# A change to a kernel

A Trainium2 kernel in Tile. Each change is traced through the code before it is run; then its result is given, and at the end why.

## The inputs

From the reference program:

~~~python
D_MODEL = 1024
BATCH = 1
SEQ = 2048
DEPTH = 1
PLE_DIM = 256
MIX_WIDTH = D_MODEL
GDN_WIDTH = MIX_WIDTH // 2
HGRN_WIDTH = MIX_WIDTH - GDN_WIDTH
HEAD_DIM = 128
GDN_HEADS = GDN_WIDTH // HEAD_DIM
HGRN_HEADS = HGRN_WIDTH // HEAD_DIM
CONV_WIDTH = 4
GDN_CHUNK = 64
HGRN_CHUNK = 16
D_FF = 4 * D_MODEL
EPS = 1e-6
OFF_GDN_QKV = 0
OFF_GDN_Z = OFF_GDN_QKV + 3 * GDN_WIDTH
OFF_GDN_A = OFF_GDN_Z + GDN_WIDTH
OFF_GDN_B = OFF_GDN_A + GDN_HEADS
OFF_HG_F = OFF_GDN_B + GDN_HEADS
OFF_HG_I = OFF_HG_F + HGRN_WIDTH
OFF_HG_Q = OFF_HG_I + HGRN_WIDTH
OFF_HG_G = OFF_HG_Q + HGRN_WIDTH
IN_COLS = OFF_HG_G + HGRN_WIDTH
kernel_name = 'hymba_gdn_hgrn2_sandwich_ple'
_drawn_inputs = setup_inputs
def setup_inputs(seed: int = 0) -> dict:
    key = jax.random.key(seed)
    ks = jax.random.split(key, 20)
    f32 = jnp.float32
    nrm = lambda k, shape, scale: scale * jax.random.normal(k, shape, f32)
    gain = lambda k, shape: 1.0 + 0.02 * jax.random.normal(k, shape, f32)
    return {
        'x': jax.random.normal(ks[0], (BATCH, SEQ, D_MODEL), f32),
        'p': jax.random.normal(ks[1], (DEPTH, BATCH, SEQ, PLE_DIM), f32),
        'pre_mix_norm': gain(ks[2], (DEPTH, D_MODEL)),
        'w_in': nrm(ks[3], (DEPTH, D_MODEL, IN_COLS), D_MODEL ** -0.5),
        'gdn_conv': nrm(ks[4], (DEPTH, CONV_WIDTH, 3 * GDN_WIDTH), CONV_WIDTH ** -0.5),
        'gdn_a_log': jnp.log(jax.random.uniform(ks[5], (DEPTH, GDN_HEADS), f32, 1.0, 16.0)),
        'gdn_dt_bias': nrm(ks[6], (DEPTH, GDN_HEADS), 0.1),
        'gdn_norm': gain(ks[7], (DEPTH, HEAD_DIM)),
        'hgrn_lb_logits': nrm(ks[8], (DEPTH, HGRN_WIDTH), 1.0),
        'hgrn_norm': gain(ks[9], (DEPTH, HEAD_DIM)),
        'w_out': nrm(ks[10], (DEPTH, MIX_WIDTH, D_MODEL), MIX_WIDTH ** -0.5),
        'post_mix_norm': gain(ks[11], (DEPTH, D_MODEL)),
        'pre_mlp_norm': gain(ks[12], (DEPTH, D_MODEL)),
        'w_mlp_up': nrm(ks[13], (DEPTH, D_MODEL, D_FF), D_MODEL ** -0.5),
        'w_mlp_down': nrm(ks[14], (DEPTH, D_FF, D_MODEL), D_FF ** -0.5),
        'post_mlp_norm': gain(ks[15], (DEPTH, D_MODEL)),
        'w_ple_proj': nrm(ks[16], (DEPTH, PLE_DIM, D_MODEL), PLE_DIM ** -0.5),
        'ple_norm': gain(ks[17], (DEPTH, D_MODEL)),
        'w_ple_gate': nrm(ks[18], (DEPTH, D_MODEL, D_MODEL), D_MODEL ** -0.5),
    }
def setup_inputs(seed=0):
    import zlib
    import numpy as np
    out = dict(_drawn_inputs(seed))
    spreads = {}
    factors = {'gdn_a_log': 4.188,
     'gdn_dt_bias': 8.0,
     'gdn_norm': 21.2,
     'hgrn_norm': 15.867,
     'post_mix_norm': 10.544,
     'pre_mlp_norm': 14.339,
     'post_mlp_norm': 18.501,
     'ple_norm': 36.394}
    for name, (base, spread) in spreads.items():
        noise = np.random.default_rng([zlib.crc32(name.encode()), seed]).standard_normal(out[name].shape)
        drawn = base * np.exp(spread * noise) if base else spread * noise
        out[name] = __import__('jax').numpy.asarray(drawn.astype(out[name].dtype))
    for name, factor in factors.items():
        out[name] = (out[name] * factor).astype(out[name].dtype)
    return out
~~~

## The kernel

This version passes the check below. Parts that the changes do not touch are left out, as marked.

~~~python
from contextlib import ExitStack
from functools import partial
import numpy as np
import concourse.bass as bass
import concourse.tile as tile
from concourse import mybir
from concourse._compat import with_exitstack
F32 = mybir.dt.float32
F32R = mybir.dt.float32r
BF16 = mybir.dt.bfloat16
U32 = mybir.dt.uint32
AF = mybir.ActivationFunctionType
ALU = mybir.AluOpType
AX = mybir.AxisListType
PSUM = bass.MemoryType.PSUM
DRAM = bass.MemoryType.DRAM
P = 128
T = 2048
D = 1024
KD = D // P
QT = 512
NQ = T // QT
NC = QT // P
FF = 4096
PLE = 256
EPS = 1e-6
LEVELS = (1, 2, 4, 8, 16, 32, 64)
SB = 32
NB = P // SB
GR = P // (NC * NB)
GC = SB // GR
R_PREMIX, R_POSTMIX, R_PREMLP, R_POSTMLP, R_PLE = 0, 8, 16, 24, 32
R_GNORM, R_HNORM, R_LB, R_CONV = 40, 41, 42, 46
# ... lines 34 to 39 stand in the diff
OUT_STEPS = (1, 5) + tuple(range(7, 22)) + (29, 31)
OUT_LAST = (1, 5) + tuple(range(6, 19)) + (20, 24)
MLP_STEPS = (1, 7) + tuple(range(9, 27, 2))
AMID_STEPS = (1, 7) + tuple(range(12, 39, 3))
A_STEPS = ((3, 6, 7, 8, 9, 10, 12, 14) + tuple(range(16, 24)) + (24, 26, 28, 30, 32, 34, 36)
           + tuple(o for c in range(38, 54, 4) for o in (c, c + 1.5, c + 2.5))
           + (53, 55, 57, 59, 60, 61, 65, 66))
I_STEPS = (22,)
B_STEPS = (24, 26, 28, 30, 32, 34, 36, 38, 40, 42, 44, 45, 46, 48, 50, 52, 53, 54, 58, 59)
A_AHEAD = (-12, -6)
A_FIRST = (3, 7, 8, 8, 9, 10, 12, 14) + tuple(range(16, 24)) + (24, 26, 29, 32, 34, 36, 37)
A_LAST = (A_STEPS[:16] + (24, 25, 27, 28, 29, 30, 31) + tuple(range(32, 44))
# ... lines 52 to 59 stand in the diff
    c = np.zeros((P, N_CONST, P), np.float32)
    c[:, C_IDENT] = (i == j)
    c[:, C_NEG] = np.where(j <= i, 0.0, -1e30)
    c[:, C_NEG + 1] = np.where((NB - 1 - j // SB) * SB + j % SB <= i, 0.0, -1e30)
    c[:, C_UNIT] = (i % SB == GC * (j % GR) + i // SB)
    for n, s in enumerate(LEVELS):
# ... lines 66 to 72 left out
def trunk(ctx, tc, x, xT, pT, vecs, w_in, w_ab, gdn_a_log, gdn_dt_bias, w_out, w_up, w_down,
          w_ple, w_gate, consts, out):
    nc = tc.nc
    V, S, G, PE = nc.vector, nc.scalar, nc.gpsimd, nc.tensor
    cp = ctx.enter_context(tc.tile_pool(name="cp", bufs=1))
    ra = ctx.enter_context(tc.tile_pool(name="ra", bufs=10))
    wctx = ctx.enter_context(ExitStack())
    wp = wctx.enter_context(tc.tile_pool(name="wp", bufs=3, side="right"))
    st = ctx.enter_context(tc.tile_pool(name="st", bufs=2))
    sm = ctx.enter_context(tc.tile_pool(name="sm", bufs=3))
    dr = ctx.enter_context(tc.tile_pool(name="dr", bufs=1, space=DRAM))
    pm = ctx.enter_context(tc.tile_pool(name="pm", bufs=2, space=PSUM))
    def bank(name, pool=None):
        return (pool or pm).tile([P, QT], F32, tag="ps", name=name)
    def blk(c):
        return slice(c * P, (c + 1) * P)
    mixers = ctx.enter_context(ExitStack())
    pp = mixers.enter_context(tc.tile_pool(name="pp", bufs=3, space=PSUM))
    ph = pp
# ... lines 92 to 98 stand in the diff
    rows = cp.tile([N_ROWS, P], F32, name="rows")
    dec = cp.tile([4, 2], F32, name="dec")
    ident = cst[:, C_IDENT, :]
    negm = cst[:, C_NEG : C_NEG + 2, :]
    unit = cst[:, C_UNIT, :].rearrange("p (g i) -> p g i", i=SB)
    mask = [cst[:, C_MASK + n, : P if n else P // 2] for n in range(len(LEVELS))]
    cols = cp.tile([P, N_ROWS], F32, name="cols")
    ple_w = cp.tile([P, KD], F32, name="ple_w")
    def col(r):
        return cols[:, r : r + 1]
    lg = cols[:, R_LB : R_LB + 4]
    bounds = cp.tile([P, 5, 4], F32, name="bounds")
# ... lines 111 to 119 stand in the diff
        V.reciprocal(lb1, lb)
        V.tensor_tensor(lb, lb, lb1, ALU.mult)
        V.tensor_tensor(lb, lb, lb, ALU.subtract)
        V.tensor_scalar(ha, lb, -0.5, 0.5, ALU.mult, ALU.add)
        V.tensor_scalar(hna, ha, -1.0, None, ALU.mult)
        V.tensor_tensor(hb, lb, ha, ALU.add)
        S.activation(nexpa, dec[:, 0:1], AF.Exp)
        V.tensor_scalar(nexpa, nexpa, -1.0, None, ALU.mult)
    mhalf = cp.tile([P, NC], F32, name="mhalf")
    V.memset(mhalf, -0.5)
    one = cm.tile([P, P], F32, name="one")
    ones = cp.tile([P, P], F32R, name="ones")
    V.memset(one, 1.0)
    V.tensor_copy(ones, one)
    def rsqrt(v):
        G.tensor_tensor(v, v, mhalf, ALU.pow)
    def split(t, eng, raw):
        S.activation(t[:, 0], raw, AF.Copy)
        eng.tensor_tensor(t[:, 1], raw, t[:, 0], ALU.subtract)
    def weights(name, src, k=KD):
        w = wp.tile([P, 2, k, P], F32R, tag="whl", name=f"w_{name}")
        raw = wp.tile([P, k, P], F32, tag="raw", name=f"raw_{name}", bufs=2)
        nc.sync.dma_start(raw, src)
        split(w, G, raw)
# ... lines 144 to 149 left out
    def reload(key, name):
        w = wp.tile([P, 2, KD, P], F32R, tag="whl", name=f"w_{name}")
        nc.sync.dma_start(w.bitcast(F32).rearrange("p h k n -> p (h k n)"), cached[key])
        return w
    def gemm(ps, terms):
        n = len(terms)
        for i, (a, b) in enumerate(terms):
            PE.matmul(ps, a, b, start=i == 0, stop=i == n - 1)
    def project(ps, w, xt):
        terms = []
        for k, xk in enumerate(xt):
            terms += [(w[:, 0, k, :], xk[:, 0, :]), (w[:, 0, k, :], xk[:, 1, :]), (w[:, 1, k, :], xk[:, 0, :])]
        gemm(ps, terms)
    def operand(pool, src, name, scale=None, rsb=None, raw=None, stage=None):
        if raw is None:
            raw = stage.tile([P, QT], F32, tag="ld", name=f"raw_{name}", bufs=2)
            nc.sync.dma_start(raw, src)
        if scale is not None:
            V.scalar_tensor_tensor(raw, raw, scale, rsb, ALU.mult, ALU.mult)
        t = pool.tile([P, 2, QT], F32R, tag="ring", name=name)
        split(t, V, raw)
        return t
    def plain(t):
        return t[:, 1].bitcast(F32)
    def split_in_place(t):
        S.activation(t[:, 0], plain(t), AF.Copy)
        V.tensor_tensor(t[:, 1], plain(t), t[:, 0], ALU.subtract)
    pair, turns = [False], [0]
    def squares(acc, src, k, name, eng=V):
        if acc is None:
            acc = st.tile([P, QT], F32, tag="acc", name=f"acc_{name}", bufs=3)
            S.activation(acc, src, AF.Square)
        else:
            turns[0] += 1
            if pair[0] and turns[0] % 2:
                sq = st.tile([P, QT], F32, tag="late", name=f"sq_{name}_{k}")
            else:
                sq = st.tile([P, QT], F32, tag="sq", name=f"sq_{name}_{k}", bufs=1)
            S.activation(sq, src, AF.Square)
            eng.tensor_tensor(acc, acc, sq, ALU.add)
        return acc
    def spread(m, name):
        rd = dr.tile([1, QT], F32, name=f"rd_{name}")
        nc.sync.dma_start(rd.rearrange("o (p n) -> (o p) n", n=NC), m)
        return rd
    def spread_load(rd, name, pool=None, tag="rsb", bufs=2):
        rsb = (pool or st).tile([P, QT], F32, tag=tag, name=f"rsb_{name}", bufs=bufs)
        nc.sync.dma_start(rsb, rd.broadcast_to([P, QT]))
        return rsb
    def row_norm(acc, scale, eps, name):
        out = []
        for _ in norm_steps(acc, scale, eps, name, out.append):
            pass
        return out[0]
    def tok(q):
        return slice(q * QT, (q + 1) * QT)
    mixd = [[dr.tile([P, QT], F32, name=f"mixd{q}_{k}") for k in range(KD)] for q in range(NQ)]
    h1d = [[dr.tile([P, QT], F32, name=f"h1d{q}_{k}") for k in range(KD)] for q in range(NQ)]
    h2d = [[dr.tile([P, QT], F32, name=f"h2d{q}_{k}") for k in range(KD)] for q in range(NQ)]
    ed = [[dr.tile([P, QT], F32, name=f"ed{q}_{k}") for k in range(KD)] for q in range(NQ)]
    yod = {q: [dr.tile([P, QT], F32, name=f"yod{q}_{d}") for d in range(KD)] for q in (0, 2, 3)}
    ple_r = [None] * NQ
    def norm_steps(acc, scale, eps, name, done, pool=None):
# ... lines 213 to 219 stand in the diff
        S.activation(row, ps[0:1, :], AF.Copy)
        sd = dr.tile([1, QT], F32, name=f"sd_{name}")
        nc.sync.dma_start(sd, row)
        yield
        m = sm.tile([P, NC], F32, tag="m", name=f"m_{name}")
        nc.sync.dma_start(m, sd.rearrange("o (p n) -> (o p) n", n=NC))
        yield
        V.tensor_scalar(m, m, scale, eps, ALU.mult, ALU.add)
        rsqrt(m)
        yield
        rd = dr.tile([1, QT], F32, name=f"rd_{name}")
        nc.sync.dma_start(rd.rearrange("o (p n) -> (o p) n", n=NC), m)
        done(rd)
    def stage_ple(i, name):
        raw = wp.tile([P, KD, P], F32, tag="raw", name=f"raw_{name}", bufs=2)
        nc.sync.dma_start(raw.rearrange("p (d k) n -> p d k n", k=2),
                          w_ple[4 * i : 4 * i + 4].rearrange("d p k n -> p d k n"))
        def ready(eng):
            w = wp.tile([P, 2, KD, P], F32R, tag="whl", name=f"w_{name}")
            for half in range(2):
                sl = slice(half * KD // 2, (half + 1) * KD // 2)
# ... lines 241 to 255 stand in the diff
        return ra if (turn[0] - 1) % 28 < 10 else second[0]
    xin = {}
    def mix_operands(q, lag=0):
        xin[q] = []
        for k in range(KD + lag):
            if k < KD:
                t = next_pool().tile([P, 2, QT], F32R, tag="ring", name=f"mixT{q}_{k}")
                nc.sync.dma_start(plain(t), mixd[q][k])
                xin[q].append(t)
# ... lines 265 to 267 left out
    order = [(int(s[0]), int(s[1])) for s in OUT_ORDER.split()]
    load_of, last_use, tile_of = [], [], []
    for j, (q, d) in enumerate(order):
        recent = [n for n in range(len(tile_of)) if tile_of[n] == d and n in load_of[-SHARE:]]
        if not recent:
            recent = [len(tile_of)]
            tile_of.append(d)
            last_use.append(j)
        load_of.append(recent[0])
# ... lines 277 to 282 left out
    def stage_out(n):
        staged_out[n] = wp.tile([P, KD, P], F32, tag="raw", name=f"raw_out{n}", bufs=2)
        nc.sync.dma_start(staged_out[n], w_out[tile_of[n]])
    def ready_out(n):
        ready[n] = wp.tile([P, 2, KD, P], F32R, tag="whl", name=f"w_out{n}")
        split(ready[n], V, staged_out.pop(n))
    def ready_halves(n):
        ready[n] = wp.tile([P, 2, KD, P], F32R, tag="whl", name=f"w_out{n}")
        raw = staged_out.pop(n)
        for sl in (slice(0, KD // 2), slice(KD // 2, KD)):
            split(ready[n][:, :, sl], V, raw[:, sl])
            yield
    clock, agenda = [0], {}
    def tick():
        for gen in agenda.pop(clock[0], ()):
            next(gen, None)
        clock[0] += 1
    def half():
        for gen in agenda.pop(clock[0] - 0.5, ()):
            next(gen, None)
# ... lines 303 to 368 stand in the diff
        def flat(t):
            return t.rearrange("p a b -> p (a b)")
        def mt(name, tag, bufs=1, shape=(P, NC, P)):
            return mp.tile(list(shape), F32, tag=tag, name=name, bufs=bufs)
        hist = mp.tile([P, 12, 3], F32, name="hist")
# ... lines 374 to 378 left out
        for t in (*um.values(), *part.values(), xt_full):
            G.memset(t, 0.0)
        state = {}
        for h in range(8):
            s0 = mp.tile([P, P], F32, tag=f"S{h}", name=f"S{h}_0", bufs=2)
            G.memset(s0, 0.0)
            state[h] = s0
        def x_scale(q):
            ss2 = sm.tile([P, 2, NC], F32, tag="ss2", name=f"ss2_x{q}")
            rows4 = x[tok(q), :].rearrange("(p c) d -> p c d", c=NC)
            halves, loaded = [(c, a) for c in range(NC) for a in range(2)], []
            for i in range(len(halves) + 1):
                if i < len(halves):
                    c, a = halves[i]
                    t = m2.tile([P, QT], F32, tag="ld", name=f"xs{q}_{c}_{a}", bufs=2)
                    nc.sync.dma_start(t, rows4[:, c, a * QT : (a + 1) * QT])
                    loaded.append(t)
                if i:
                    c, a = halves[i - 1]
                    t = loaded.pop(0)
                    S.activation(t, t, AF.Square, accum_out=ss2[:, a, c : c + 1])
                yield
            ss = sm.tile([P, NC], F32, tag="ss", name=f"ss_x{q}")
            V.tensor_tensor(ss, ss2[:, 0, :], ss2[:, 1, :], ALU.add)
            V.tensor_scalar(ss, ss, 1.0 / D, EPS, ALU.mult, ALU.add)
            rsqrt(ss)
            yield
            x_r[q] = spread(ss, f"x{q}")
        def stage(name, src, k=KD):
            raw = wp.tile([P, k, P], F32, tag="raw", name=f"raw_{name}", bufs=2)
            nc.sync.dma_start(raw, src)
            def ready():
                w = wp.tile([P, 2, k, P], F32R, tag="whl", name=f"w_{name}")
                split(w, V, raw)
# ... lines 413 to 416 left out
        def decays(ps, q):
# ... lines 418 to 427 left out
            for c in range(NC):
                V.tensor_tensor_scan(gb[0:4, blk(c)], one[0:4, :], sp[:, blk(c)], 0.0, ALU.mult, ALU.add)
# ... lines 430 to 437 left out
            ps = bank(f"ps_gb_{q}", ph)
            for c in range(NC):
                PE.transpose(ps[:, c * 36 : (c + 1) * 36], back[:, blk(c // 2)] if c % 2 else gb[:, blk(c)],
                             ident[:36, :36])
# ... lines 442 to 445 left out
        def boundary():
            w = cols[:, R_CONV : R_CONV + 36].rearrange("p (t j) -> p t j", t=3)
            V.tensor_tensor(bound, hist, w[:, 0, :, None].broadcast_to([P, 12, 3]), ALU.mult)
            for tap, n in ((1, 2), (2, 1)):
                t = sm.tile([P, 12, n], F32, tag="bt", name=f"bt{tap}", bufs=1)
                V.tensor_tensor(t, hist[:, :, tap:], w[:, tap, :, None].broadcast_to([P, 12, n]), ALU.mult)
                V.tensor_tensor(bound[:, :, :n], bound[:, :, :n], t, ALU.add)
        def conv_silu(ps, j, name, tag, bufs, back):
            acc = m2.tile([P, QT], F32, tag="tmp", name=f"acc_{name}")
# ... lines 455 to 477 left out
        def turned(src, name, pool=None):
# ... lines 479 to 486 left out
        def finish(q, h, pso, zt, extra, eps, n):
            og = st.tile([P, QT], F32, tag="late", name=f"og_{n}")
            sq = st.tile([P, QT], F32, tag="acc", name=f"osq_{n}", bufs=3)
# ... lines 490 to 496 left out
            rsb = spread_load(rd[0], n)
# ... lines 498 to 506 left out
        def gdn_mixer(q, h, live):
# ... lines 508 to 555 left out
            for c in range(0, NC, 2):
                ps = (of_h if c else of_g).rearrange("p (a b i) -> p a b i", a=2, b=2)
                for b, src in enumerate((kT, qT)):
                    for a in range(2):
                        for g in range(NB)[:: -1 if a else 1]:
                            first = slice(g * SB, P)
                            if a:
                                first = slice((NB - 1 - g) * SB, P) if b else slice(0, (g + 1) * SB)
# ... lines 564 to 588 left out
            xs = mt(f"xs_{n}", "xs", 1, (P, GC, SB))
# ... lines 590 to 619 left out
            xt = mt(f"xt_{n}", "xt", 1, (P, NC, P // 2))
# ... lines 621 to 702 left out
        def fold(dst, src, func, scale=1.0):
# ... lines 704 to 707 left out
        def hgrn_mixer(q, h, live):
# ... lines 709 to 791 left out
            s.append(mp.tile([P, P], F32, tag=f"S{4 + h}", name=f"S_{n}", bufs=2))
# ... lines 793 to 843 left out
        def at(t, gen, offsets):
            for o in offsets:
                agenda.setdefault(t + o, []).append(gen)
# ... lines 847 to 874 left out
        def early_outs():
            for j, (q, d) in enumerate(order):
                for n in range(3, len(tile_of)):
                    if ready_at(n) == j:
                        at(clock[0], ready_halves(n), (0, 1))
# ... lines 880 to 882 left out
                ps, w = bank(f"mmo_{q}_{d}"), ready[load_of[j]]
                for i in range(3 * KD):
                    k, term = i // 3, i % 3
                    PE.matmul(ps, w[:, term // 2, k, :], xin[q][k][:, term % 2, :], start=i == 0, stop=i == 3 * KD - 1)
                    if i % 4 == 3 and i + 1 < 3 * KD:
                        yield
                        while i > KD and held_y:
                            nc.sync.dma_start(*held_y.pop())
                y = m2.tile([P, QT], F32, tag="ld", name=f"yo{q}_{d}", bufs=2)
                S.activation(y, ps, AF.Copy)
                square_sums[q] = squares(square_sums[q], ps, d, f"o{q}")
                finished.append(j)
                held_y.append((yod[q][d], y))
                yield
        staged, split_w = {}, {}
        def stage_work(j):
            if j < len(works) and works[j][3] == 0:
                staged[j] = stage(works[j][0], works[j][2])
        def split_work(j):
            if j < len(works):
                split_w[j] = staged.pop(j)() if j in staged else reload(works[j][1], works[j][0])
        def keep_work(j):
            if works[j][3] == 0:
                keep(works[j][1], split_w[j])
        def load_x(q):
            rsb = spread_load(x_r[q], f"x{q}", m2, "rsx", 1)
            raws = {}
            def load(k):
                raws[k] = m2.tile([P, QT], F32, tag="ld", name=f"raw_xt{q}_{k}", bufs=2)
                nc.sync.dma_start(raws[k], xT[blk(k), tok(q)])
            def scale(k):
                V.scalar_tensor_tensor(raws[k], raws[k], col(R_PREMIX + k), rsb, ALU.mult, ALU.mult)
            def ready(k):
                t = ra.tile([P, 2, QT], F32R, tag="ring", name=f"xt{q}_{k}")
                split(t, V, raws.pop(k))
                xts[q].append(t)
            xts[q] = []
# ... lines 920 to 922 left out
            for k in (2, 4):
                t = wp.tile([P, 2, QT], F32, tag="raw", name=f"raw_xt{q}_{k}", bufs=2)
                nc.sync.dma_start(t, xT[k * P : (k + 2) * P, tok(q)].rearrange("(k p) t -> p k t", p=P))
# ... lines 926 to 939 left out
        def down_sums(g):
            a = [wp.tile([P, 2, QT], F32, tag="raw", name=f"wd{g}_{i}", bufs=2) for i in range(2)]
            for i in range(2):
                nc.sync.dma_start(a[i].rearrange("p c n -> p (c n)"), w_down[blk(g + i * FF // P // 2), :])
# ... lines 944 to 946 left out
            V.tensor_tensor(a21, a11, a21, ALU.subtract)
            yield
            V.tensor_tensor(a11, a22, a11, ALU.subtract)
            V.tensor_tensor(a12, a12, a11, ALU.subtract)
            yield
            for i, names in enumerate((("2", "3"), ("4", "1"))):
                c = dr.tile([P, 2 * QT], F32, name=f"sumd{g}_{i}")
                nc.sync.dma_start(c, a[i].rearrange("p c n -> p (c n)"))
                for k, n in enumerate(names):
                    sumd[n, g] = c, k
        per_q = SPT * (1 + 8 * 4)
        starts = [per_q * q + 5 + n * i for q, m, n in ((1, 6, 14), (2, 5, 16), (3, 5, 16)) for i in range(m)]
        for g, t in enumerate(starts):
            at(t, down_sums(g), (0, 4, 6, 10))
        for q in range(1, NQ):
# ... lines 962 to 987 stand in the diff
                        PE.matmul(ps, *terms[i], start=i == 0, stop=i == nt - 1)
                    if s == SPT - 1 and h is None:
                        at(clock[0], decays(ps, q), (0, 2, 3, 5) if q else (0, 2, 4, 7))
                    tick()
                    if s == SPT - 1 and h is not None:
                        then(ps, q, h, g, b)
            outs = early_outs()
            while clock[0] <= last or len(finished) * SPT < clock[0] - end:
                next(outs)
                half()
                next(outs)
                tick()
            outs.close()
            nc.sync.dma_start(*held_y.pop())
    pp = ctx.enter_context(tc.tile_pool(name="pq", bufs=4, space=PSUM))
    po = ctx.enter_context(tc.tile_pool(name="pr", bufs=2, space=PSUM))
    ctx.enter_context(tc.tile_pool(name="pad", bufs=1)).tile([P, 48], F32, name="pad")
    second.append(ctx.enter_context(tc.tile_pool(name="rb", bufs=18, reuse_waits="tile")))
# ... lines 1006 to 1009 left out
    def later(gen, offsets):
        for o in offsets:
            agenda.setdefault(clock[0] + o, []).append(gen)
    def mm(ps, a, b, start, stop):
# ... lines 1014 to 1016 left out
        PE.matmul(ps, a, b, start=start, stop=stop)
    def product(ps, w, xt, start=True, stop=True):
        terms = []
        for wk, xk in zip(w, xt):
            terms += [(wk[0], xk[:, 0, :]), (wk[0], xk[:, 1, :]), (wk[1], xk[:, 0, :])]
        n = len(terms)
        for i, (a, b) in enumerate(terms):
# ... lines 1024 to 1028 left out
    def late(src, name):
        t = st.tile([P, QT], F32, tag="late", name=name)
        nc.sync.dma_start(t, src)
        return t
    h1_r = [None] * NQ
    def rstd_steps(acc, scale, eps, name, done, pool=None, home=None, wait=False):
        hl = st.tile([P, 2, QT], F32R, tag="hl", name=f"hl_{name}", bufs=1)
        split(hl, V, acc)
        yield
        ps = bank(f"nrm_{name}", pool or pp)
        PE.matmul(ps, ones, hl[:, 0, :], start=True, stop=False)
        PE.matmul(ps, ones, hl[:, 1, :], start=False, stop=True)
        r = home() if home else st.tile([P, QT], F32, tag="rsb", name=f"r_{name}", bufs=2)
        t = st.tile([P, QT], F32, tag="sq", name=f"rr_{name}", bufs=1)
        V.tensor_scalar(acc, ps, scale, eps, ALU.mult, ALU.add)
        S.activation(r, acc, AF.Ln)
        S.activation(r, r, AF.Exp, scale=-0.5)
        S.activation(t, r, AF.Square)
        V.tensor_tensor(t, t, acc, ALU.mult)
# ... lines 1048 to 1051 left out
        done(r)
    def row_of(rows, q):
        def store(r):
            rows[q] = dr.tile([1, QT], F32, name=f"row{len(kept_rows)}")
            kept_rows.append(rows[q])
            nc.sync.dma_start(rows[q], r[0:1, :])
        return store
    kept_rows = []
    def residual(q, y_of, rsb, skip, gain, dst, name, sums=None):
        xk = late(skip(0), f"x{name}{q}_0")
        y = y_of(0)
        total, put = None, None
        for d in range(KD):
# ... lines 1065 to 1069 left out
            V.scalar_tensor_tensor(y, y, col(gain + d), rsb, ALU.mult, ALU.mult)
            V.tensor_tensor(y, y, xk, ALU.add)
# ... lines 1072 to 1074 left out
            xk, y = nxt, ynxt
# ... lines 1076 to 1090 left out
    def normed(q, ys, acc, skip, gain, dst, name, sums=None, pool=None):
# ... lines 1092 to 1101 left out
    def passed(q):
        rsb = spread_load(o_r[q], f"po{q}")
# ... lines 1104 to 1108 left out
        yield from rstd_steps(total, 1.0 / D, EPS, f"h{q}", row_of(h1_r, q), po, wait=True)
    def run(gen):
        for _ in gen:
# ... lines 1112 to 1130 left out
        held = []
# ... lines 1132 to 1153 left out
    def up_operands(half, rsb):
        qs = (2 * half, 2 * half + 1)
        start_operands(half)
        rsb = rsb()
# ... lines 1158 to 1192 left out
        w = wp.tile([P, 2, KD, P], F32R, tag="whl", name=f"w_u{them[0][0]}")
# ... lines 1194 to 1200 left out
    made, held = {q: [None] * KD for q in range(NQ)}, {}
# ... lines 1202 to 1215 left out
    for j, (q, d) in enumerate(order):
# ... lines 1217 to 1225 left out
            u_raw = [wp.tile([P, 2, QT], F32, tag="raw", name=f"u_raw{i}", bufs=2) for i in range(2)]
# ... lines 1227 to 1262 left out
        acc = square_sums[q] = squares(square_sums[q], ps, d, f"o{q}")
# ... lines 1264 to 1271 left out
        elif all(of != q for of, _ in order[j + 1 :]):
            later(rstd_steps(acc, 1.0 / D, EPS, f"o{q}", row_of(o_r, q), po, wait=True),
# ... lines 1274 to 1284 left out
        return bp[0 if n % 10 < 2 else 1].tile(shape, dtype, tag="blk", name=name)
# ... lines 1286 to 1293 left out
        for k, src in (("11", a1[:, :kh]), ("21", a2[:, :kh]), ("22", a2[:, kh:]), ("12", a1[:, kh:])):
# ... lines 1295 to 1319 left out
    STRASSEN_DOWN = True
# ... lines 1321 to 1342 left out
    def up(half, g, x, between, together=False):
# ... lines 1344 to 1352 left out
        for i, (w, m) in enumerate(seven):
# ... lines 1354 to 1360 left out
            if together and i == 2:
                rest = seven[2:]
# ... lines 1363 to 1404 left out
    def down_pair(half, j):
# ... lines 1406 to 1413 left out
        else:
            raw = plain(a)
            tile, at = sumd[wn, g]
# ... lines 1417 to 1426 left out
    def down(half, between):
        qs = (2 * half, 2 * half + 1)
        acc = [None, None]
# ... lines 1430 to 1437 left out
        def copies(ps, n):
            y[n] = [ytile(f"y{n}_{half}_{d}") for d in range(4)]
            for t, b in zip(y[n], ps):
                S.activation(t, b, AF.Copy)
# ... lines 1442 to 1446 left out
        for i, (wn, hn) in enumerate(DOWN):
            first = STRASSEN_DOWN or i % 2 == 0
            final = STRASSEN_DOWN or i % 2 == 1
            if first:
                odd = (i if STRASSEN_DOWN else i // 2) % 2
                ps = [bank(f"d{half}_{i}_{d}", (pm, pm, po, po)[d] if odd else pp) for d in range(4)]
            for g in range(NG):
                j = i * NG + g
                if j == 2:
                    next(stored.pop(0), None)
                ple_bank[0] = pp if odd else pm
                for gen in between.get(ND - j, ()):
                    next(gen, None)
                down_pair(half, j + LOOK)
                a, b = ring.pop((half, j))
                for d in range(4):
                    mm(ps[d], a[:, 0, blk(d)], b[:, 0, :], first and g == 0, False)
                    mm(ps[d], a[:, 0, blk(d)], b[:, 1, :], False, False)
                    mm(ps[d], a[:, 1, blk(d)], b[:, 0, :], False, final and g == NG - 1)
            if STRASSEN_DOWN:
# ... lines 1467 to 1475 left out
                elif i == 4:
                    sums(ps, "21", "22")
                    close(0, y["21"])
                    end(0, pp)
# ... lines 1480 to 1494 left out
    def gate_operands(q):
        xin[q] = []
        for k in range(KD):
# ... lines 1498 to 1500 left out
            xin[q].append(t)
            yield
    gated = {}
    def gate_weights(half, d):
# ... lines 1505 to 1509 left out
        for k in range(2):
# ... lines 1511 to 1513 left out
            split(t.rearrange("p h k n -> p h (k n)"), V, raw)
            gated[half, d].append(t)
# ... lines 1516 to 1519 left out
    nxt = {}
    gen = up_weights(0, 1, nxt)
    next(gen)
    up(0, 0, x, {2: [gen], 3: [gen]}, True)
    wctx.close()
# ... lines 1525 to 1561 stand in the diff
            if half == 0 and g == 0:
                continue
            between = {}
            if g + 1 < NG:
                nxt = {}
                gen = up_weights(half, g + 1, nxt)
# ... lines 1568 to 1577 left out
        if half == 0:
            x, nxt = {}, {}
            gen = up_weights(1, 0, x)
            between = {i: [gen] for i in range(1, 8)}
            ops = up_operands(1, lambda: [spread_load(h1_r[q], f"n{q}") for q in (2, 3)])
            for i in (ND - 4, *range(ND - 8, ND - 67, -3)):
                between.setdefault(i, []).append(ops)
# ... lines 1585 to 1591 stand in the diff
            for n, o in enumerate(ops):
                for i in range(56 - 8 * n, 56 - 8 * n - 9, -1):
                    between.setdefault(i, []).append(o)
        down(half, between)
        for v in between.values():
            for gen in v:
                run(gen)
        assert not stored
    def embedded(q, d, rsb):
        t = turn_block([P, 2, QT], F32, f"eg{q}_{d}")
        nc.sync.dma_start(t[:, 0], ed[q][d])
        V.scalar_tensor_tensor(t[:, 0], t[:, 0], ple_w[:, d : d + 1], rsb, ALU.mult, ALU.mult)
        return t
    def last_tile(q, d, w):
        t = es.pop((q, d))
        full = ytile("last")
        V.tensor_tensor(full, xin[q][d][:, 0, :], xin[q][d][:, 1, :], ALU.add)
        for a in range(2):
            sl = slice(a * QT // 2, (a + 1) * QT // 2)
            ps = bank(f"mmg_{q}_{d}_{a}", pp)[:, : QT // 2]
# ... lines 1612 to 1616 left out
            puts.append((out[blk(d), q * QT + a * QT // 2 : q * QT + (a + 1) * QT // 2], th))
            while len(puts) > 1 - a:
                nc.sync.dma_start(*puts.pop(0))
    rsb = {q: spread_load(ple_r[q], f"pg{q}", None, "acc", 3) for q in (0, 1)}
    es, puts = {(q, 0): embedded(q, 0, rsb[q]) for q in (0, 1)}, []
    for half in range(2):
        qs = (2 * half, 2 * half + 1)
# ... lines 1624 to 1626 left out
        for d in range(KD):
            w = gated.pop((half, d))
# ... lines 1629 to 1631 left out
            if d + 1 == KD and half == 0:
                rsb = {q: spread_load(ple_r[q], f"pg{q}", None, "acc", 3) for q in (2, 3)}
            for s, q in enumerate(qs):
                if (q, d) == (NQ - 1, KD - 1):
                    last_tile(q, d, w)
                    continue
                ps = bank(f"mmg_{q}_{d}", pp)
                product(ps, columns(*w), xin[q])
                nq, nd = (q, d + 1) if d + 1 < KD else (q + 2, 0)
                if nq < NQ:
                    es[nq, nd] = embedded(nq, nd, rsb[nq])
                t = es.pop((q, d))
# ... lines 1644 to 1648 left out
                puts.append((out[blk(d), tok(q)], th))
# ... lines 1650 to 1653 left out
    while agenda:
# ... lines 1655 to 1659 left out
def kernel(x, p, pre_mix_norm, w_in, gdn_conv, gdn_a_log, gdn_dt_bias, gdn_norm, hgrn_lb_logits,
# ... lines 1661 to 1663 left out
    from concourse.bass_utils import run_bass_kernel_spmd as _run
    a = np.asarray
    w = a(w_in)[0]
# ... lines 1667 to 1669 left out
    ab = np.zeros((D, P), w.dtype)
    ab[:, 0:4], ab[:, 32:36] = w[:, 2048:2052], w[:, 2052:2056]
    given = [
        ("x", a(x)[0]), ("xT", a(x)[0].T), ("pT", a(p)[0, 0].T), ("vecs", vecs),
        ("w_in", tiles(np.concatenate([w[:, :2048], w[:, 2056:]], axis=1))),
        ("w_ab", tiles(ab)[0]),
# ... lines 1676 to 1681 left out
    for name, v in given:
        v = np.ascontiguousarray(v)
        arrays[f"in_{name}_dram"] = v
        args.append(nc.dram_tensor(f"in_{name}_dram", v.shape, mybir.dt.from_np(v.dtype),
                                   kind="ExternalInput").ap())
    args.append(nc.dram_tensor("out_0_dram", (D, T), F32, kind="ExternalOutput").ap())
# ... lines 1688 to 1691 left out
~~~

## The check

Each version is built for the chip and then run in the instruction-level simulator with its race detector on. The run must end, and the outputs must be finite and agree with the reference within bounds. A version can fail by a data race, a semaphore race, a deadlock, NaN or inf, wrong values, a read of memory that it has not written, or a refusal by the build. The simulator fills memory that was never written with NaN and refuses most reads of bytes that still belong to an earlier tile. Tile gives a tile its slot at its first write; tiles of one tag take their slots in the order in which the code first writes them, while other ready work may be reordered; a deadlock over slots is found when the kernel is built.

## Change 1, to the kernel above

~~~diff
--- before.py
+++ after.py
@@ -34,6 +34,7 @@
 N_ROWS = R_CONV + 48
 C_IDENT, C_NEG, C_UNIT, C_MASK = 0, 1, 3, 4
 N_CONST = C_MASK + len(LEVELS)
+FIRST = 4
 OUT_ORDER = ("00 01 02 03 04 05 06 07 17 16 15 12 13 14 10 11 20 21 30 22 31 23 32 24 33 34 25 26 27 35 36 37")
 SHARE = 6
 TOGETHER = ((1, 7), (1, 6))
@@ -52,8 +53,8 @@
           + (44, 47, 49, 50, 51, 52, 54, 55))
 B_LAST = tuple(range(24, 34)) + (35, 36, 37, 39, 41, 42, 43, 44, 46, 47)
 LAST = 44
-EMBED_STEPS = (tuple(range(2, 14, 2)) + tuple(range(20, 32, 2)) + tuple(range(36, 48, 2)) + tuple(range(52, 60, 2))
-               + tuple(range(66, 78)))
+EMBED_STEPS = (tuple(range(2, 14)) + tuple(range(20, 32, 2)) + tuple(range(36, 48, 2)) + tuple(range(52, 60, 2))
+               + tuple(range(66, 79)))
 def constants():
     j = np.arange(P)[:, None]
     i = np.arange(P)[None, :]
@@ -92,7 +93,7 @@
     at_all = mixers.enter_context(tc.tile_pool(name="pa", bufs=1, space=PSUM)).tile([P, QT], F32, name="at_all")
     po = mixers.enter_context(tc.tile_pool(name="po", bufs=1, space=PSUM))
     of_g, of_h = (po.tile([P, QT], F32, name=f"of_{n}") for n in "gh")
-    for t in (at_all, of_g, of_h):
+    for t in (at_all, of_g):
         V.memset(t, 0.0)
     cm = mixers.enter_context(tc.tile_pool(name="cm", bufs=1))
     cst = cm.tile([P, N_CONST, P], F32, name="cst")
@@ -111,9 +112,6 @@
     lb, lb1, ha, hna, hb = (bounds[:, i] for i in range(5))
     nexpa = cp.tile([4, 1], F32, name="nexpa")
     def vectors():
-        ps = bank("ps_rows", pp)
-        PE.transpose(ps[:, :N_ROWS], rows, ident[:N_ROWS, :N_ROWS])
-        V.tensor_copy(cols, ps[:, :N_ROWS])
         V.tensor_scalar(ple_w, cols[:, R_PLE : R_PLE + KD], 0.5, None, ALU.mult)
         V.tensor_tensor(lb, lg, lg, ALU.subtract)
         S.activation(lb, lb, AF.Exp)
@@ -213,7 +211,7 @@
         hl = st.tile([P, 2, QT], F32R, tag="hl", name=f"hl_{name}", bufs=1)
         split(hl, V, acc)
         yield
-        ps = bank(f"nrm_{name}", pool or pp)
+        ps = bank(f"nrm_{name}", pool() if pool else pp)
         PE.matmul(ps, ones, hl[:, 0, :], start=True, stop=False)
         PE.matmul(ps, ones, hl[:, 1, :], start=False, stop=True)
         row = acc[0:1, :]
@@ -241,15 +239,8 @@
                 split(w[:, :, sl], eng, raw[:, sl])
             return w
         return ready
-    def embed_tile(q, d, w, pt, accs, pool, bufs):
-        ps = bank(f"mme_{q}_{d}")
-        project(ps, w[:, :, 2 * (d % 4) : 2 * (d % 4) + 2], pt)
-        e = pool.tile([P, QT], F32, tag="ld", name=f"e{q}_{d}", bufs=bufs)
-        S.activation(e, ps, AF.Copy)
-        accs[q] = squares(accs[q], ps, d, f"e{q}")
-        return lambda: nc.sync.dma_start(ed[q][d], e)
     ctx.enter_context(tc.manual_schedule(engines={mybir.EngineType.PE}))
-    x_r, xts, accs = {}, {0: []}, {0: None, 1: None}
+    x_r, xts = {}, {0: []}
     turn, second = [0], []
     def next_pool():
         turn[0] += 1
@@ -303,66 +294,113 @@
     with ExitStack() as ectx:
         es = ectx.enter_context(tc.tile_pool(name="es", bufs=1))
         with tc.manual_schedule(engines={mybir.EngineType.SP, mybir.EngineType.Activation, mybir.EngineType.DVE}):
-            ple0 = stage_ple(0, "plea0")
+            def staged_raw(name, src):
+                t = wp.tile([P, KD, P], F32, tag="raw", name=f"raw_{name}", bufs=2)
+                nc.sync.dma_start(t, src)
+                return t
+            ple = [stage_ple(0, "plea0")]
             praw = [es.tile([P, 2, QT], F32, name=f"praw{q}") for q in range(2)]
-            nc.sync.dma_start(praw[0], pT[:, tok(0)].rearrange("(k p) t -> p k t", p=P))
-            rows4 = x[tok(0), :].rearrange("(p c) d -> p c d", c=NC)
+            def load_p(q):
+                nc.sync.dma_start(praw[q], pT[:, tok(q)].rearrange("(k p) t -> p k t", p=P))
+            load_p(0)
             xs = es.tile([P, NC, D], F32, name="xs")
-            for c in range(0, NC, 2):
-                nc.sync.dma_start(xs[:, c : c + 2], rows4[:, c : c + 2])
+            for c in range(NC):
+                if c == 2:
+                    ple.append(stage_ple(1, "plea1"))
+                nc.sync.dma_start(xs[:, c], x[c * P : (c + 1) * P, :])
             nc.sync.dma_start(ident, consts[:, C_IDENT])
             nc.sync.dma_start(rows, vecs)
+            raw_ab = staged_raw("ab", w_ab)
+            xraw = es.tile([P, KD, QT], F32, name="xraw")
+            for k in range(0, KD, 2):
+                if k == 2:
+                    load_p(1)
+                nc.sync.dma_start(xraw[:, k : k + 2], xT[k * P : (k + 2) * P, tok(0)].rearrange("(k p) t -> p k t", p=P))
+            raw_first = staged_raw("first", w_in[FIRST])
             nc.sync.dma_start(dec[:, 0:1], gdn_a_log.rearrange("o h -> h o"))
             nc.sync.dma_start(dec[:, 1:2], gdn_dt_bias.rearrange("o h -> h o"))
-            nc.sync.dma_start(praw[1], pT[:, tok(1)].rearrange("(k p) t -> p k t", p=P))
-            ple1 = stage_ple(1, "plea1")
-            xraw = es.tile([P, KD, QT], F32, name="xraw")
-            def load_xraw(ks):
-                for k in ks:
-                    nc.sync.dma_start(xraw[:, k : k + 2],
-                                      xT[k * P : (k + 2) * P, tok(0)].rearrange("(k p) t -> p k t", p=P))
-            load_xraw((0, 2))
-            ple = [ple0(V), None]
-            pts = [[operand(ra, None, f"pT{q}_{k}", raw=praw[q][:, k]) for k in range(2)] for q in range(1)]
+            nc.sync.dma_start(cst[:, C_NEG:], consts[:, C_NEG:])
+            stores = []
+            def embed_out(q, d, ps):
+                e = es.tile([P, QT], F32, tag="ld", name=f"e{q}_{d}", bufs=9)
+                S.activation(e, ps, AF.Copy)
+                stores.append((ed[q][d], e))
+            def embed_terms(d, pt):
+                terms = []
+                for k, xk in enumerate(pt):
+                    w = ple[d // 4][:, :, 2 * (d % 4) + k]
+                    terms += [(w[:, 0], xk[:, 0, :]), (w[:, 0], xk[:, 1, :]), (w[:, 1], xk[:, 0, :])]
+                return terms
+            def embed_first(d):
+                ps = bank(f"mme_0_{d}", (pm, pm, pp, pp)[d % 4])
+                gemm(ps, embed_terms(d, pts[0]))
+                return ps
+            ple[0] = ple[0](V)
+            pts = [[operand(ra, None, f"pT0_{k}", raw=praw[0][:, k]) for k in range(2)]]
             ss = sm.tile([P, NC], F32, tag="ss", name="ss_x0")
-            for c in range(NC):
-                if c % 2:
-                    V.tensor_tensor(xs[:, c], xs[:, c], xs[:, c], ALU.mult)
-                    V.tensor_reduce(ss[:, c : c + 1], xs[:, c], AX.X, ALU.add)
-                else:
-                    S.activation(xs[:, c], xs[:, c], AF.Square, accum_out=ss[:, c : c + 1])
+            rest = es.tile([P, 1], F32, name="ss_rest")
+            S.activation(xs[:, 0], xs[:, 0], AF.Square, accum_out=ss[:, 0:1])
+            for d in range(2):
+                embed_out(0, d, embed_first(d))
+            S.activation(xs[:, 2], xs[:, 2], AF.Square, accum_out=ss[:, 2:3])
+            S.activation(xs[:, 3, :QT], xs[:, 3, :QT], AF.Square, accum_out=rest)
+            V.tensor_tensor(xs[:, 1], xs[:, 1], xs[:, 1], ALU.mult)
+            V.tensor_reduce(ss[:, 1:2], xs[:, 1], AX.X, ALU.add)
+            ple[1] = ple[1](V)
+            V.tensor_tensor(xs[:, 3, QT:], xs[:, 3, QT:], xs[:, 3, QT:], ALU.mult)
+            V.tensor_reduce(ss[:, 3:4], xs[:, 3, QT:], AX.X, ALU.add)
+            V.tensor_tensor(ss[:, 3:4], ss[:, 3:4], rest, ALU.add)
             V.tensor_scalar(ss, ss, 1.0 / D, EPS, ALU.mult, ALU.add)
             rsqrt(ss)
-            stores = []
-            for d in range(4):
-                stores.append(embed_tile(0, d, ple[0], pts[0], accs, es, 9))
-                if d == 1:
-                    vectors()
-            pts.append([operand(ra, None, f"pT1_{k}", raw=praw[1][:, k]) for k in range(2)])
-            ple[1] = ple1(V)
-            x_r[0] = spread(ss, "x0")
-            rsb = spread_load(x_r[0], "x0")
-            load_xraw((4, 6))
-            nc.sync.dma_start(cst[:, C_NEG:], consts[:, C_NEG:])
-            done = []
+            for d in range(2, 4):
+                embed_out(0, d, embed_first(d))
+            ps_rows = bank("ps_rows", pp)
+            PE.transpose(ps_rows[:, :N_ROWS], rows, ident[:N_ROWS, :N_ROWS])
+            V.tensor_copy(cols, ps_rows[:, :N_ROWS])
+            split_first = [wp.tile([P, 2, KD, P], F32R, tag="whl", name="w_ab0")]
+            S.activation(split_first[0][:, 0], raw_ab, AF.Copy)
+            embed_out(0, 4, embed_first(4))
+            embed_out(0, 5, embed_first(5))
+            diag = es.tile([P, NC, P], F32, name="diag")
+            V.tensor_tensor(diag, ident[:, None, :].broadcast_to([P, NC, P]), ss[:, :, None].broadcast_to([P, NC, P]),
+                            ALU.mult)
+            V.tensor_tensor(split_first[0][:, 1], raw_ab, split_first[0][:, 0], ALU.subtract)
+            sixth = embed_first(6)
+            rsb = of_h
+            for c in range(NC):
+                PE.matmul(rsb[:, blk(c)], one, diag[:, c], start=True, stop=True)
+            seventh = embed_first(7)
+            embed_out(0, 6, sixth)
             def scale_x(k):
                 if k < KD:
                     V.scalar_tensor_tensor(xraw[:, k], xraw[:, k], col(R_PREMIX + k), rsb, ALU.mult, ALU.mult)
-            def put_x():
-                k = len(xts[0])
+            scale_x(0)
+            scale_x(1)
+            ps_ab, wab = bank("mm_ab0"), split_first[0]
+            for k in range(KD):
                 xts[0].append(operand(ra, None, f"xt0_{k}", raw=xraw[:, k]))
-            for d, q in [(d, 1) for d in range(4)] + [(d, q) for d in range(4, KD) for q in range(2)]:
-                stores.append(embed_tile(q, d, ple[d // 4], pts[q], accs, es, 9))
-                stores.pop(0)()
-                if done:
-                    scale_x(len(done) - 1)
-                if len(done) > 4:
-                    put_x()
-                done.append(d)
-            while len(xts[0]) < KD:
-                put_x()
-            for f in stores:
-                f()
+                xk = xts[0][-1]
+                if k == 0:
+                    embed_out(0, 7, seventh)
+                    pts.append([operand(ra, None, f"pT1_{i}", raw=praw[1][:, i]) for i in range(2)])
+                if k == 4:
+                    split_first.append(wp.tile([P, 2, KD, P], F32R, tag="whl", name="w_first"))
+                    split(split_first[1], V, raw_first)
+                scale_x(k + 2)
+                for i, (a, b) in enumerate(((wab[:, 0, k], xk[:, 0]), (wab[:, 0, k], xk[:, 1]), (wab[:, 1, k], xk[:, 0]))):
+                    PE.matmul(ps_ab, a, b, start=k + i == 0, stop=k == KD - 1 and i == 2)
+                if k % 2 == 0:
+                    filler = bank(f"mme_1_{4 + k // 2}", pp)
+                for i, (a, b) in enumerate(embed_terms(4 + k // 2, pts[1])[3 * (k % 2) :][:3]):
+                    PE.matmul(filler, a, b, start=k % 2 == 0 and i == 0, stop=k % 2 == 1 and i == 2)
+                if k % 2:
+                    embed_out(1, 4 + k // 2, filler)
+                while len(stores) > 2:
+                    nc.sync.dma_start(*stores.pop(0))
+            vectors()
+            V.memset(of_h, 0.0)
+            for s in stores:
+                nc.sync.dma_start(*s)
     with mixers as mctx:
         mp = mctx.enter_context(tc.tile_pool(name="mp", bufs=1))
         m2 = mctx.enter_context(tc.tile_pool(name="m2", bufs=2))
@@ -962,26 +1000,22 @@
             at(per_q * (q - 1) + 30, x_scale(q), range(0, 33, 3))
             at(per_q * q, load_x(q), range(-9, 0))
             call(per_q * q, boundary)
-        for q in range(2):
-            at(0, norm_steps(accs[q], 1.0 / D, EPS, f"e{q}", partial(ple_r.__setitem__, q)),
-               [4 * q + i for i in (0, 2, 4, 5, 6)])
         with tc.manual_schedule(engines={mybir.EngineType.SP}):
-            stage_work(0)
-            stage_work(1)
-            split_work(0)
+            split_w.update(enumerate(split_first))
             stage_work(2)
-            split_work(1)
             for j, (name, key, src, q, h, then, g, b) in enumerate(works):
                 split_work(j + 2)
                 stage_work(j + 3)
                 keep_work(j)
-                ps = bank(f"mm_{name}")
+                ps = ps_ab if j == 0 else bank(f"mm_{name}")
                 w, xt = split_w.pop(j), xts[q]
                 terms = []
-                for k, xk in enumerate(xt):
+                for k, xk in enumerate(xt if j else ()):
                     terms += [(w[:, 0, k, :], xk[:, 0, :]), (w[:, 0, k, :], xk[:, 1, :]), (w[:, 1, k, :], xk[:, 0, :])]
                 nt = len(terms)
                 for s in range(SPT):
+                    if not nt:
+                        half()
                     for i in range(s * nt // SPT, (s + 1) * nt // SPT):
                         if i == (2 * s + 1) * nt // (2 * SPT):
                             half()
@@ -1525,37 +1559,46 @@
     bp.append(ctx.enter_context(tc.tile_pool(name="bp", bufs=8, side="right", reuse_waits="tile")))
     run(gen)
     x = nxt
-    def late_embedding(qs):
+    def late_embedding():
         views = lambda t: t.rearrange("p h (k n) -> p h k n", n=P)
-        w, pts = [], {q: [] for q in qs}
+        w, pts = [], {q: [] for q in (1, 2, 3)}
         def get(name, to, src):
             raw = ytile(f"raw_{name}")
             nc.sync.dma_start(raw.rearrange("p (d k n) -> p d k n", k=2, n=P) if to is w else raw, src)
             to.append(next_pool().tile([P, 2, QT], F32R, tag="ring", name=name))
             split(to[-1], V, raw)
-        for q in qs:
+        for q in pts:
             for k in range(2):
                 get(f"pT{q}_{k}", pts[q], pT[blk(k), tok(q)])
             yield
         for i in range(KD // 2):
             get(f"w_ple{i}", w, w_ple[2 * i : 2 * i + 2].rearrange("d p k n -> p d k n"))
             yield
-        accs, store = {q: None for q in qs}, None
-        for q in qs:
+        store, norm, done = None, None, {(0, d) for d in range(KD)} | {(1, d) for d in range(4, KD)}
+        for q in range(NQ):
+            acc = None
             for d in range(KD):
                 if store:
                     nc.sync.dma_start(*store)
-                ps = bank(f"mme_{q}_{d}", ple_bank[0])
-                project(ps, views(w[d // 2])[:, :, 2 * (d % 2) : 2 * (d % 2) + 2], pts[q])
+                    store = None
                 e = ytile(f"e{q}_{d}")
-                S.activation(e, ps, AF.Copy)
-                accs[q] = squares(accs[q], ps, d, f"e{q}", G)
-                store = ed[q][d], e
-                yield
+                if (q, d) in done:
+                    nc.sync.dma_start(e, ed[q][d])
+                    acc = squares(acc, e, d, f"e{q}", G)
+                else:
+                    ps = bank(f"mme_{q}_{d}", ple_bank[0])
+                    project(ps, views(w[d // 2])[:, :, 2 * (d % 2) : 2 * (d % 2) + 2], pts[q])
+                    S.activation(e, ps, AF.Copy)
+                    acc = squares(acc, ps, d, f"e{q}", G)
+                    store = ed[q][d], e
+                if (q, d) not in done or d % 2:
+                    if norm:
+                        next(norm, None)
+                    yield
+            norm = norm_steps(acc, 1.0 / D, EPS, f"e{q}", partial(ple_r.__setitem__, q), lambda: ple_bank[0])
         nc.sync.dma_start(*store)
-        for q in qs:
-            yield from norm_steps(accs[q], 1.0 / D, EPS, f"e{q}", partial(ple_r.__setitem__, q), ple_bank[0])
-            yield
+        yield from norm
+        yield
     ple_bank = [None]
     for half in range(2):
         for g in range(NG):
@@ -1585,7 +1628,7 @@
         else:
             gen = first_gates()
             between = {i: [gen] for i in (3, 1)}
-            ple = late_embedding((2, 3))
+            ple = late_embedding()
             for j in EMBED_STEPS:
                 between.setdefault(ND - j, []).append(ple)
             ops = [gate_operands(0), gate_operands(1)]
~~~

### Trace

1. Hunks in order.
 - `FIRST = 4`; `EMBED_STEPS` gets more entries.
 - `of_h` leaves the early memset.
 - `vectors()` loses the transpose of `rows`.
 - `norm_steps` calls `pool()`.
 - `embed_tile` and `accs` go.
 - The opening block is rewritten: `xs` layout, staged `raw_ab`/`raw_first`, `diag`, `rsb = of_h`, `ps_ab`, fillers; tags `raw` (2), `whl` (3), `ring` (10), `ld` (9), `ps` in `pm` (2) and `pp` (3).
 - The early norms of q 0 and 1 go; work 0 has no terms.
 - `late_embedding` covers all four q.

2. Token order. `xs[:, c]` now holds row c*128+p, where it held 4p+c. Does the scale follow? `diag[p,c,i] = ident[p,i]*ss[p,c]`, and `one.T @ diag[:, c]` gives `rsb[m, c*128+i] = ss[i,c]`, the value of token c*128+i. For token 300: c=2, p=44, column 2*128+44=300. It matches. The dropped `x_r[0]` has no visible reader: the printed calls load x for `range(1, NQ)`.

3. Sums. Column 0 and 2 come from ScalarE; column 1 from the VectorE reduce; column 3 is the reduce of columns 512 on, plus `rest`, which ScalarE wrote from `xs[:, 3, :QT]`. All four are written before `V.tensor_scalar(ss, ...)`.

4. `of_h` as scale. Four start/stop matmuls fill columns 0-511 of one bank. Each `start` clears bits over the bank, not data (the Trainium skill, "PSUM — Partial Sum Buffer"), and each group is complete when the next opens, so nothing is lost. `scale_x` has one PSUM tensor and one SBUF tensor, within the limit of one PSUM tensor input. `V.memset(of_h, 0.0)` follows the last `scale_x` on VectorE and precedes the mixers. The bits stay set; a later matmul with or without start meets zeros, as that page says seed 0 is safe either way.

5. Slots of `raw`: plea0, plea1, ab, first. SP is in program order, so `raw_ab` waits for the split of plea0, and `raw_first` for the split of plea1. Can those splits wait on something behind them on SP? The plea1 split stands on VectorE after `xs[:, 1]` work, and on ScalarE after `embed_out(0, 1)` and `xs[:, 3]`. All their DMAs (plea0, praw0, xs, plea1) precede `raw_ab`. No cycle. `dec`, `cst[:, C_NEG:]` and the stores lie behind `raw_first` but are read only later.

6. Slots of `whl`: ple0, ple1, w_ab0, then w_first at k == 4. w_first needs ple0 free; its last reader is `embed_first(3)`, earlier on TensorE. Work 2's tile takes ple1, last read by the fillers, which also precede.

7. PSUM slots. `pm`: 0_0, 0_1, 0_4, 0_5, ab0. ab0 needs the copy of 0_4, which is on ScalarE before `embed_out(0, 6, sixth)`. `pp`: 0_2, 0_3, rows, 0_6, 0_7, 1_4, 1_5, 1_6, 1_7. 0_6 waits for the copy of 0_2; 1_4 for `V.tensor_copy(cols, ...)`; 1_5 (k=2) for `embed_out(0, 6)`; 1_6 for `embed_out(0, 7)` at k=0. Each lies before the filler in its engine's order. The banks total 2+3+1+2 = 8.

8. Cross order at k=0. ScalarE: copy 0_6, Copy of xt0_0, copy 0_7, pT1 copies. xt0_0 needs `scale_x(0)`, which needs the diag matmuls; these need `diag`, `ss` and `cols`. TensorE issues the rows transpose, 4, 5, 6, the diag matmuls and 7 in that order. `diag` waits for `cols` only by VectorE order, and for GpSimd's rsqrt. The operands of 4 to 6 are ready. Does `bank` for 0_7 block? It takes the bank of 0_3, already copied. No cycle.

9. `ring` in `ra`: pT0 (2), xt0_0, pT1 (2), xt0_1 to xt0_7, 12 tiles for 10 slots. The last two reuse pT0's, whose last reader `seventh` is done by then. The total stays 12, as before. `ld`: 12 tiles over 9 slots; after k=0 the loop drains eight stores to two, so the tenth tile at k=3 finds its slot's store issued.

10. Groups. `ps_ab` starts at k+i == 0 and stops at k=7, i=2. The filler starts at even k, i=0, and stops at odd k, i=2; `embed_terms(...)[3*(k%2):][:3]` yields three terms for each k. They are in different banks, so the interleaving clears no bit. k=0,1 make column 4; k=6,7 make 7. Those are exactly the (1, 4..7) of `done`.

11. Work 0: `terms` is empty, `half()` runs once for each s, decays is scheduled at s == SPT-1 with `ps_ab`. `split_w` has 0 and 1, so `keep_work` finds both. That `works[1]` is `w_in[4]` rests on left-out lines; the printed ones neither confirm nor contradict it.

12. `vectors` now runs after the loop. `scale_x` reads `cols`, which is copied from `ps_rows` before it. `ple_w`, `lb` and `nexpa` have no reader inside the block. `dec` is loaded by then.

13. `late_embedding` steps. Yields: 3 + 4, q0 4, q1 4+2, q2 8, q3 8 = 33. The last norm splits on call 34 and calls `done` on 38. `EMBED_STEPS` has 12+6+6+4+13 = 41 calls. Each earlier norm needs five advances: q0's gets six in q1, the others eight. So every `ple_r[q]` is set before the final `spread_load`.

14. Banks of those norms. Call 12 is at j=13, call 13 at j=20. Taking `FF/2/P` = 16 for NG, the split lies in i=0 and the matmul in i=1. Would a stale bank choice collide with the four accumulators? `lambda: ple_bank[0]` is evaluated at the matmul, after `ple_bank[0] = pp if odd else pm`; at j=20 the accumulators are in `pm`/`po` and the norm is in `pp`. Closed.

15. `hl` has one slot, held from j=13 to 20, 30 to 36, 54 to 56, 71 to 72. Another norm begun and multiplied inside such a span would deadlock against TensorE's fixed order. The printed `end(0, pp)` comes after i=4, j=79, and the `stored` step is at j=2; both are outside. Other users would be in left-out lines.

16. Stored tiles. For q0 and (1, 4..7), `nc.sync.dma_start(e, ed[q][d])` reads DRAM tiles written in the opening block; the stores went out through `stores`, all drained after the loop. Tile orders the pair by completion semaphore. (1,3)'s store is issued at d=4 and then cleared, so it is not repeated. The final `store` is (3,7).

17. Ring in the second half. Embedding takes 10 `next_pool` tiles instead of 8; with 16 gate operands that is 26 of 28. The next 16 tiles find 2 + 10 = 12 slots before a gate tile, as 4 + 8 = 12 did. In `acc` (3 slots) the embedding holds at most the current sum and the previous norm's, no more than the two sums of the old form.

18. Space: `diag` adds 2 KiB and `rest` a pad within `es`, which closes before the mixer pools open; growth is small.

19. Weighing. Nothing printed fails. The riskiest new access is `rsb = of_h` as both scale and later score bank, closed by `V.memset(of_h, 0.0)` after the last `scale_x`. What remains is possible only in left-out lines: the order of `works` against `FIRST`, and other users of `hl`. The forecast is a pass.

Verdict before the run: it passes the check (chance of passing: 77 in 100).

### Result

The version passed the check. It also gave the right result on a Trainium2 chip.

## Why change 1 passed

A near version deadlocked:

~~~text
DeadlockException: Deadlock detected!
Tile nrm_e0_23344 (needed by I-23345, InstMatmult from kernel.py::215) is waiting for a slot of tag 'ps' of pool 'pm' (bufs=2); all of that tag's slots are held by d1_1_0_23243, d1_1_1_23244.
If the tiles on a line above must be live at the same time, raise bufs= for their tag or give some of them another tag.
  line 1731, in kernel: with tile.TileContext(nc) as tc:
~~~

From that version to this one:

~~~diff
--- before.py
+++ after.py
@@ -212,5 +212,5 @@
         split(hl, V, acc)
         yield
-        ps = bank(f"nrm_{name}", pool or pp)
+        ps = bank(f"nrm_{name}", pool() if pool else pp)
         PE.matmul(ps, ones, hl[:, 0, :], start=True, stop=False)
         PE.matmul(ps, ones, hl[:, 1, :], start=False, stop=True)
@@ -1596,5 +1596,5 @@
                         next(norm, None)
                     yield
-            norm = norm_steps(acc, 1.0 / D, EPS, f"e{q}", partial(ple_r.__setitem__, q), ple_bank[0])
+            norm = norm_steps(acc, 1.0 / D, EPS, f"e{q}", partial(ple_r.__setitem__, q), lambda: ple_bank[0])
         nc.sync.dma_start(*store)
         yield from norm
~~~

The easiest break is the bank of the q 0 norm in `late_embedding`. `norm_steps` splits in one advance and multiplies in the next, and `down` can change pools between the two.

Counting gives 3 + 4 + 4 = 11 calls before that norm is built. Call 12 falls at j=13 and call 13 at j=20. With 16 values of g per product (the printed `starts` also counts 6 + 5 + 5), j=13 is in i=0 and j=20 in i=1. `ple_bank[0] = pp if odd else pm` gives `pm` first, then `pp`.

The near version passed `ple_bank[0]` as an argument, so the value was read at j=13 and stayed `pm`. At i=1 the accumulators sit in `(pm, pm, po, po)`. The message shows exactly that: `nrm_e0` waits for tag 'ps' of `pm`, both slots held by `d1_1_0` and `d1_1_1`. TensorE order is fixed by `manual_schedule`, and those tiles still need later matmuls behind the waiting one.

`lambda: ple_bank[0]` with `pool() if pool else pp` reads the pool at the matmul, giving `pp`. The q 1 norm crosses likewise, from j=30 (i=1) to j=36 (i=2), where a stale `pp` would meet four accumulators; this is not run. The deciding rule is in the code: an argument is evaluated when the generator is built. The message confirms it.

The trace in hindsight. The forecast was right. Step 14 decided it: calls 12 and 13 at j=13 and j=20, the bank read at the matmul, the norm in `pp`. The recount of 33 yields, 41 entries and `done` on call 38 holds.

Step 4 is false in "The bits stay set": by the PSUM page each of the four start matmuls clears the whole bank's bits, so after the last only columns 384 to 511 have theirs set, and 0 to 383 are clear. The zeros from `V.memset(of_h, 0.0)` are safe in either state, so its conclusion stands.

Steps 11 and 15 left the order of `works` and other users of `hl` to left-out lines; the passing build and correct result settle both for this version.

To carry over. When a generator that allocates a PSUM tile some advances after it is built is spread over a loop that alternates bank pools, map each advance to its loop index and check that the pool it uses is not one whose slots the accumulators all hold at the allocation; choosing the pool at the allocation, not when the generator is built, is the cure used here.
